# A change to a kernel

A Trainium2 kernel in Tile for eight cores. Each change is traced through the code before it is run; then its result is given, and at the end why.

## The inputs

From the reference program:

~~~python
D_MODEL = 1024
BATCH = 1
SEQ = 512
DEPTH = 2
N_EVEN = (DEPTH + 1) // 2
N_ODD = DEPTH // 2
A_HEADS = 8
A_HEAD_DIM = 64
IDX_HEADS = 4
IDX_DIM = 64
TOPK_MAX = 256
Q_BLOCK = 128
B_HEADS = 4
B_DK = 64
B_DV = 128
GLA_RANK = 16
GLA_TAU = 16.0
GLA_CHUNK = 64
C_WIDTH = D_MODEL
CONV_WIDTH = 31
REL_BUCKETS = 32
REL_MAX_EXACT = 16
REL_MAX_DIST = 128
EPS = 1e-6
A_W = A_HEADS * A_HEAD_DIM
B_KW = B_HEADS * B_DK
B_VW = B_HEADS * B_DV
EVEN_SPLIT = [A_W, A_W, A_W, A_W,
              IDX_HEADS * IDX_DIM, IDX_DIM, IDX_HEADS,
              B_KW, B_KW, B_VW, B_VW, GLA_RANK]
EVEN_COLS = int(sum(EVEN_SPLIT))
ODD_SPLIT = [C_WIDTH, C_WIDTH, C_WIDTH]
ODD_COLS = int(sum(ODD_SPLIT))
MIX_W = A_W + B_VW
kernel_name = "hybrid_dsa_gla_conformer_block"
_drawn_inputs = setup_float32
def setup_float32(seed: int = 0) -> dict:
    key = jax.random.key(0)
    ks = jax.random.split(key, 20)
    f32 = jnp.float32
    nrm = lambda k, shape, s: jax.random.normal(k, shape, f32) * s
    return {
        "x": nrm(ks[0], (BATCH, SEQ, D_MODEL), 1.0),
        "rel_bias": nrm(ks[1], (REL_BUCKETS, A_HEADS), 0.5),
        "norm_even": 1.0 + nrm(ks[2], (N_EVEN, D_MODEL), 0.02),
        "w_in_even": nrm(ks[3], (N_EVEN, D_MODEL, EVEN_COLS), D_MODEL ** -0.5),
        "w_gla_lr": nrm(ks[4], (N_EVEN, GLA_RANK, B_KW), GLA_RANK ** -0.5),
        "b_gla_lr": nrm(ks[5], (N_EVEN, B_KW), 0.1),
        "gla_norm": 1.0 + nrm(ks[6], (N_EVEN, B_DV), 0.02),
        "w_out_even": nrm(ks[7], (N_EVEN, MIX_W, D_MODEL), MIX_W ** -0.5),
        "norm_odd": 1.0 + nrm(ks[8], (N_ODD, D_MODEL), 0.02),
        "w_in_odd": nrm(ks[9], (N_ODD, D_MODEL, ODD_COLS), D_MODEL ** -0.5),
        "conv_w": nrm(ks[10], (N_ODD, CONV_WIDTH, C_WIDTH), CONV_WIDTH ** -0.5),
        "conv_b": nrm(ks[11], (N_ODD, C_WIDTH), 0.02),
        "conv_ln_g": 1.0 + nrm(ks[12], (N_ODD, C_WIDTH), 0.02),
        "conv_ln_b": nrm(ks[13], (N_ODD, C_WIDTH), 0.02),
        "w_out_odd": nrm(ks[14], (N_ODD, C_WIDTH, D_MODEL), C_WIDTH ** -0.5),
        "norm_f": 1.0 + nrm(ks[15], (D_MODEL,), 0.02),
    }
def setup_float32(seed=0):
    import zlib
    import numpy as np
    out = dict(_drawn_inputs(seed))
    spreads = {}
    factors = {'norm_even': 2.949,
     'b_gla_lr': 2.97,
     'gla_norm': 6.568,
     'norm_odd': 6.336,
     'conv_b': 4.409,
     'conv_ln_g': 7.643,
     'conv_ln_b': 8.0,
     'norm_f': 2.864}
    for name, (base, spread) in spreads.items():
        noise = np.random.default_rng([zlib.crc32(name.encode()), seed]).standard_normal(out[name].shape)
        drawn = base * np.exp(spread * noise) if base else spread * noise
        out[name] = __import__('jax').numpy.asarray(drawn.astype(out[name].dtype))
    for name, factor in factors.items():
        out[name] = (out[name] * factor).astype(out[name].dtype)
    return out
def setup_inputs():
    return {k: jnp.asarray(v).astype(jnp.bfloat16) for k, v in setup_float32(0).items()}
~~~

## The kernel

This version passes the check below.

~~~python
import math
from contextlib import ExitStack
import numpy as np
import ml_dtypes
from concourse import mybir
import concourse.bass as bass
BF = mybir.dt.bfloat16
F32 = mybir.dt.float32
I16 = mybir.dt.int16
AF = mybir.ActivationFunctionType
OP = mybir.AluOpType
AX = mybir.AxisListType
ALL = ("core_a", "core_b", "hbm")
GRP = [list(range(8))]
EPS = 1e-6
NEG = -30000.0
def input_shard_spec():
    return {
        "x": (None, ALL, None),
        "conv_w": (None, None, ALL),
        "conv_b": (None, ALL),
    }
def _bucket(d):
    if d < 16:
        return d
    v = np.float32(np.log(np.float32(d) / np.float32(16))) / np.float32(math.log(8.0)) * np.float32(16)
    return min(16 + int(np.float32(v)), 31)
def _consts():
    cb = np.zeros((128, 343), np.float32)
    for j in range(2):
        cb[64 * j : 64 * j + 64, 0:64] = np.arange(64)[:, None] <= np.arange(64)[None, :]
    for hp in range(4):
        for j in range(2):
            for b in range(16):
                cb[32 * hp + 16 * j + b, 167 + 64 * j + 63 - b] = 1.0
    le = lambda t: -(np.arange(64)[:, None] <= np.asarray(t)[None, :]).astype(np.float32)
    t = np.arange(64)
    mid = np.array([15, 47])
    cb[:64, 64:128] = le(t) - le(mid[t // 32])
    cb[:64, 128:130] = le(mid)
    cb[:64, 130:132] = le([63, 63]) - le(mid)
    cb[:64, 132:134] = le([47, 47]) - le(mid)
    cb[:64, 134:135] = le([63])
    cb[:, 135:167] = np.tile(np.eye(32), (4, 1))
    oh = np.zeros((33, 1024), np.float32)
    for u in range(1024):
        d = 511 - u
        oh[32 if d < 0 else _bucket(d), u] = 1.0
    tab = np.zeros((8, 16), np.float32)
    for c in range(8):
        tab[c, :8] = np.arange(8) < c
        tab[c, 8] = 64 * c
        tab[c, 9] = 64 * c - 320
    b16 = lambda a: a.astype(ml_dtypes.bfloat16)
    return b16(cb), b16(oh), tab
def kernel(tc, ins, outs):
    nc = tc.nc
    V, S, G, T = nc.vector, nc.scalar, nc.gpsimd, nc.tensor
    out = outs[0]
    cb_np, oh_np, tab_np = _consts()
    cb_d = nc.inline_tensor(cb_np, name="kc_bf")
    oh_d = nc.inline_tensor(oh_np, name="kc_oh")
    tab_d = nc.inline_tensor(tab_np, name="kc_tab")
    rdram = nc.dram_tensor("relbias_tab", [8, 1024], BF)
    ET = mybir.EngineType
    def gated(inst, dep):
        tc.add_manual_dep(inst.ins, dep.name, mybir.DependencyInfo(mybir.DependencyClass.Sync, mybir.DependencyReason.DATA), reason="queue order")
    with tc.sbuf_pool(name="sb", bufs=1) as P, tc.sbuf_pool(name="sw", bufs=4) as PW, tc.psum_pool(name="psl", bufs=4) as PL, tc.psum_pool(
        name="psa", bufs=4
    ) as PA, tc.manual_schedule(engines={ET.PE, ET.SP, ET.Activation, ET.DVE, ET.Pool}), ExitStack() as es:
        TAGS = {"junk0": "jk", "junk1": "jk", "junk2": "jk"}
        for a, b in (
            ("xg", "thg"),
            ("xh", "tht"),
            ("rl0", "dc"),
            ("rl1", "dg_"),
            ("bias", "nn"),
            ("cp", "sc"),
            ("oh", "x1"),
            ("rsb", "pay"),
            ("xl", "hn1"),
            ("wgb", "vc"),
            ("az", "ln"),
            ("ez", "thl"),
            ("lz", "sl_"),
            ("nz", "xf"),
        ):
            TAGS[a] = TAGS[b] = "sh_" + a
        def st(shape, dt, name):
            if name in ("wk", "wv", "wq", "wqk", "wvb", "wga"):
                return PW.tile(shape, dt, name=name, tag="w8")
            return P.tile(shape, dt, name=name, tag=TAGS.get(name, name))
        def ps(shape, name, dt=F32):
            return PA.tile(shape, dt, name=name, tag="ps")
        def psl(shape, name, dt=F32):
            return PL.tile(shape, dt, name=name, tag="psl")
        kiA = st([64, 8, 64], F32, "kiA")
        kTA = st([128, 8, 256], BF, "kTA")
        vA = st([128, 4, 512], BF, "vA")
        kvA = st([128, 8, 260], BF, "kvA")
        h1x = [st([128, 8, 128], BF, f"h1{j}") for j in range(4)]
        rA = st([128, 8, 64], F32, "rA")
        rec = st([128, 8, 64], BF, "rec")
        recg = st([128, 8, 64], BF, "recg")
        y0 = st([128, 8, 256], BF, "y0")
        y1 = st([128, 8, 256], BF, "y1")
        RX = dict(kiA=kiA, kTA=kTA, vA=vA, kvA=kvA, rA=rA, rec=rec, recg=recg, y0=y0, y1=y1)
        RX.update({f"h1{j}": t for j, t in enumerate(h1x)})
        cc = es.enter_context(tc.collective(replica_groups=GRP, shared_outs=[t[:] for t in RX.values()], sems=len(RX)))
        SEM = dict(zip(RX, cc.sems))
        mhalf = st([128, 1], F32, "mhalf")
        V.memset(mhalf[:], -0.5)
        epsc = st([128, 1], F32, "epsc")
        V.memset(epsc[:], EPS)
        S.preload_act_table_set("natural_log_exp_and_others")
        x2 = st([128, 512], BF, "x2")
        nc.sync.dma_start(out=x2[0:64, :], in_=ins["x"][0, :, 0:512])
        S.dma_start(out=x2[64:128, :], in_=ins["x"][0, :, 512:1024])
        vecg = st([8, 128], BF, "vecg")
        S.dma_start(out=vecg[:], in_=ins["norm_even"][0].rearrange("(k p) -> k p", p=128))
        we = ins["w_in_even"][0].rearrange("(k p) n -> p k n", p=128)
        wkw = st([128, 8, 68], BF, "wkw")
        nc.sync.dma_start(out=wkw[:], in_=we[:, :, 2304:2372])
        wqi = st([128, 8, 256], BF, "wqi")
        nc.sync.dma_start(out=wqi[:], in_=we[:, :, 2048:2304])
        cb = st([128, 343], BF, "cb")
        S.dma_start(out=cb[:], in_=cb_d[:, :])
        wglr = st([17, 256], BF, "wglr")
        S.dma_start(out=wglr[0:16, :], in_=ins["w_gla_lr"][0])
        S.dma_start(out=wglr[16:17, :], in_=ins["b_gla_lr"][0:1, :])
        dif = st([128, 256], F32, "dif")
        G.iota(dif[:], [[1, 256]], base=0, channel_multiplier=-1, allow_small_or_imprecise_dtypes=True)
        tb = st([128, 256], F32, "tb")
        for u in range(2):
            sl = slice(64 * u, 64 * u + 64)
            G.iota(tb[sl, :], [[1, 256]], base=1 + 256 * u, channel_multiplier=0, allow_small_or_imprecise_dtypes=True)
        G.tensor_scalar(tb[:], tb[:], -(2.0 ** -110), None, OP.mult)
        idt = st([128, 128], BF, "idt")
        wz = st([128, 512], BF, "wz")
        V.memset(wz[:], 0.0)
        V.tensor_scalar(idt[:], dif[:, 0:128], 0.0, None, OP.is_equal)
        ident = idt[:]
        id32 = st([128, 128], F32, "id32")
        V.tensor_scalar(id32[:], dif[:, 0:128], 0.0, None, OP.is_equal)
        pairm = st([128, 2, 64], F32, "pairm")
        V.tensor_tensor(
            pairm[:], id32[:, 0:64].unsqueeze(1).to_broadcast([128, 2, 64]), id32[:, 64:128].unsqueeze(1).to_broadcast([128, 2, 64]), OP.add
        )
        ones32 = st([64, 128], F32, "ones32")
        V.memset(ones32[:], 1.0)
        def spin(n, name):
            p_ = ps([128, 512], "spin" + name)
            for i in range(n):
                T.matmul(p_[:], lhsT=wz[:, 0:128], rhs=wz[:], start=True, stop=True)
        spin(6, "0")
        pid = nc.sync.partition_id()
        tab = st([128, 16], F32, "tab")
        nc.sync.dma_start(out=tab[:], in_=tab_d[bass.ds(pid, 1), :].to_broadcast([128, 16]))
        relb = st([33, 8], BF, "relb")
        V.memset(relb[32:33, :], NEG)
        G.dma_start(out=relb[0:32, :], in_=ins["rel_bias"][:, :])
        oh = st([33, 1024], BF, "oh")
        G.dma_start(out=oh[:], in_=oh_d[:, :])
        i2 = st([128, 2, 2, 64], BF, "i2")
        i2l = i2[:, 0].rearrange("p a c -> p (a c)")
        i2u = i2[:, 1].rearrange("p a c -> p (a c)")
        tri = cb[:, 0:64]
        rev = cb[:, 167:343]
        cum = cb[0:64, 64:135]
        ones_k = st([128, 128], BF, "ones_k")
        V.memset(ones_k[:], 1.0 / 1024.0)
        def rms_scale(ss, name):
            pt = ps([128, 1], name + "_ps")
            T.matmul(pt[:], lhsT=pairm[:].rearrange("p a t -> p (a t)"), rhs=ss[:], start=True, stop=True)
            ms = st([128, 1], F32, name + "_ms")
            V.tensor_scalar(ms[:], pt[:], 1.0 / 1024.0, EPS, OP.mult, OP.add)
            r = st([128, 1], F32, name + "_r")
            G.tensor_tensor(r[:], ms[:], mhalf[:], OP.pow)
            return r
        def col_bcast(col, n, name):
            d = st([n, n], F32, name + "_d")
            V.tensor_scalar(d[:], id32[0:n, 0:n], col, None, OP.mult)
            pt = ps([128, n], name + "_p")
            T.matmul(pt[:], lhsT=ones32[0:n, :], rhs=d[:], start=True, stop=True)
            return pt
        def gcol(v, base):
            return v[:, base : base + 8].rearrange("p (nh j) -> p j nh", nh=2).unsqueeze(3).to_broadcast([128, 4, 2, 64])
        junk0 = st([128, 512], BF, "junk0")
        ss0 = st([128, 1], F32, "ss0")
        S.activation(junk0[:], x2[:], AF.Square, accum_out=ss0[:])
        pt0 = ps([128, 4, 128], "pt0", BF)
        for j in range(4):
            T.transpose(pt0[:, j, :], x2[:, 128 * j : 128 * j + 128], ident)
        spin(1, "z")
        pv = ps([128, 8], "pv", BF)
        T.transpose(pv[:], vecg[:], ident[0:8, 0:8])
        vg = st([128, 8], F32, "vg")
        V.tensor_copy(vg[:], pv[:])
        xg = st([128, 4, 2, 64], F32, "xg")
        V.tensor_tensor(xg[:], pt0[:].rearrange("p j (nh t) -> p j nh t", nh=2), gcol(vg, 0), OP.mult)
        r0 = rms_scale(ss0, "r0")
        spin(3, "a")
        xh = st([128, 4, 2, 64], BF, "xh")
        S.copy(xh[:], xg[:])
        xl = st([128, 4, 2, 64], BF, "xl")
        V.tensor_tensor(xl[:], xg[:], xh[:], OP.subtract)
        pr0 = col_bcast(r0[0:64, :], 64, "r0b")
        rbc = st([128, 64], F32, "rbc")
        S.copy(rbc[:], pr0[:])
        def hk(k):
            return hT[:, k % 4, k // 4, :]
        def proj_T(dst_ps, w, c0, m):
            for k in range(8):
                T.matmul(dst_ps, lhsT=w[:, k, c0 : c0 + m], rhs=hk(k), start=(k == 0), stop=(k == 7))
        def xparts():
            for a, xt in enumerate((xh, xl)):
                for k in range(8):
                    yield a * 8 + k, k, xt[:, k % 4, k // 4, :]
        pki = ps([64, 64], "pki")
        for i, k, xk in xparts():
            T.matmul(pki[:], lhsT=wkw[:, k, 0:64], rhs=xk, start=(i == 0), stop=(i == 15))
        kiT = st([64, 64], F32, "kiT")
        t_ki = V.tensor_tensor(kiT[:], pki[:], rbc[0:64, :], OP.mult).ins
        cc.remote_dma_broadcast_einops(kiA[:], kiT[:], remote_sem=SEM["kiA"], repeat="R p f -> S p R f")
        cc.wait_inc(SEM["kiA"], 16, acquire=[kiA[:]])
        hT = st([128, 4, 2, 64], BF, "hT")
        G.tensor_tensor(
            hT[:].rearrange("p j n t -> p (j n) t"), xg[:].rearrange("p j n t -> p (j n) t"), rbc[:].unsqueeze(1).to_broadcast([128, 8, 64]), OP.mult
        )
        cp = st([128, 256], F32, "cp")
        for u in range(2):
            sl = slice(64 * u, 64 * u + 64)
            V.tensor_scalar(cp[sl, :], dif[sl, :], tab[sl, 8 + u : 9 + u], -1.0e30, OP.is_gt, OP.mult)
        V.tensor_tensor(cp[:], cp[:], tb[:], OP.add)
        pqi = ps([64, 4, 64], "pqi")
        for h in range(4):
            for i, k, xk in xparts():
                T.matmul(pqi[:, h, :], lhsT=wqi[:, k, 64 * h : 64 * h + 64], rhs=xk, start=(i == 0), stop=(i == 15))
        qiT = st([64, 4, 64], F32, "qiT")
        S.copy(qiT[:], pqi[:])
        pw = ps([128, 4], "pw")
        for j in range(2):
            for i, k, xk in xparts():
                T.matmul(pw[64 * j : 64 * j + 64, :], lhsT=xk, rhs=wkw[:, k, 64:68], start=(i == 0), stop=(i == 15))
        wcol = st([128, 4], F32, "wcol")
        V.tensor_copy(wcol[:], pw[:])
        wd = st([128, 2, 64], F32, "wd")
        for pr in range(2):
            for j in range(2):
                sl = slice(64 * j, 64 * j + 64)
                V.tensor_scalar(wd[sl, pr, :], ident[sl, 64 * j : 64 * j + 64], wcol[sl, 2 * pr + j : 2 * pr + j + 1], None, OP.mult)
        def wload(name, c0, dep=None):
            w = st([128, 8, 512], BF, name)
            d = nc.sync.dma_start(out=w[:], in_=we[:, :, c0 : c0 + 512])
            if dep is not None:
                gated(d, dep)
            return w
        wgb = st([128, 8, 528], BF, "wgb")
        nc.sync.dma_start(out=wgb[:], in_=we[:, :, 3396:3924])
        wqk = st([128, 8, 512], BF, "wqk")
        nc.sync.dma_start(out=wqk[:, 0:1], in_=we[:, 0:1, 2372:2884])
        gated(nc.sync.dma_start(out=wqk[:, 1:8], in_=we[:, 1:8, 2372:2884]), t_ki)
        wvb = wload("wvb", 2884)
        wk = wload("wk", 512)
        kif = kiA[:].rearrange("p r t -> p (r t)")
        cum32 = st([64, 71], F32, "cum32")
        G.tensor_copy(cum32[:], cum)
        G.memset(i2[:], 0.0)
        for j in range(2):
            sl = slice(64 * j, 64 * j + 64)
            G.tensor_copy(i2[sl, j], ident[sl, sl].unsqueeze(1).to_broadcast([64, 2, 64]))
        lrT = st([17, 64], BF, "lrT")
        G.memset(lrT[:], 1.0)
        sf = [st([128, 2, 16], F32, f"sf{i}") for i in range(4)]
        for t in sf:
            G.memset(t[:], 0.0)
        plr = ps([16, 64], "plr")
        proj_T(plr[:], wgb, 512, 16)
        S.copy(lrT[0:16, :], plr[:])
        pz = ps([64, 256], "pz")
        rl, psc = [], []
        for pr in range(2):
            pc_ = ps([128, 512], f"psc{pr}")
            T.matmul(pc_[:], lhsT=qiT[:, 2 * pr : 2 * pr + 2, :].rearrange("p h t -> p (h t)"), rhs=kif, start=True, stop=True)
            r = st([128, 512], F32, f"rl{pr}")
            if pr == 0:
                S.activation(r[:], pc_[:], AF.Relu)
            else:
                V.tensor_scalar(r[:], pc_[:], 0.0, None, OP.max)
            rl.append(r)
        T.matmul(pz[:], lhsT=lrT[:], rhs=wglr[:], start=True, stop=True)
        pscore = ps([128, 256], "pscore")
        for pr in range(2):
            for u in range(2):
                T.matmul(
                    pscore[64 * u : 64 * u + 64, :],
                    lhsT=wd[:, pr, :],
                    rhs=rl[pr][:, 256 * u : 256 * u + 256],
                    start=(pr == 0),
                    stop=(pr == 1),
                    skip_group_check=True,
                )
            if pr == 0:
                T.matmul(pscore[:], lhsT=id32[:], rhs=cp[:], start=False, stop=False, skip_group_check=True)
        vec = st([57, 128], BF, "vec")
        G.dma_start(out=vec[0:8, :], in_=ins["norm_odd"][0].rearrange("(k p) -> k p", p=128))
        G.dma_start(out=vec[8:16, :], in_=ins["conv_ln_g"][0].rearrange("(k p) -> k p", p=128))
        G.dma_start(out=vec[16:24, :], in_=ins["conv_ln_b"][0].rearrange("(k p) -> k p", p=128))
        G.dma_start(out=vec[24:25, :], in_=ins["gla_norm"][0:1, :])
        G.dma_start(out=vec[25:26, :], in_=ins["conv_b"][0:1, :])
        G.dma_start(out=vec[26:57, :], in_=ins["conv_w"][0])
        az = st([64, 256], F32, "az")
        S.activation(az[:], pz[:], AF.Abs)
        ez = st([64, 256], F32, "ez")
        S.activation(ez[:], az[:], AF.Exp, scale=-1.0)
        nz = st([64, 256], F32, "nz")
        S.activation(nz[:], pz[:], AF.Relu, scale=-1.0)
        lz = st([64, 256], F32, "lz")
        S.activation(lz[:], ez[:], AF.Ln, bias=1.0)
        work = st([128, 256], F32, "work")
        sc = st([128, 256], F32, "sc")
        srt = st([128, 16, 8], F32, "srt")
        for b in range(16):
            srct = pscore if b == 0 else work
            V.max(srt[:, b, :], srct[:])
            if b < 15:
                V.match_replace(out=work[:], in_to_replace=srt[:, b, :], in_values=srct[:], imm_value=-3.0e38)
            if b == 0:
                S.copy(sc[:], pscore[:])
        srf = srt[:].rearrange("p b e -> p (b e)")
        swp = st([128, 128], F32, "swp")
        V.tensor_copy(swp[0:64, :], srf[64:128, ::-1])
        V.tensor_copy(swp[64:128, :], srf[0:64, ::-1])
        top = st([128, 128], F32, "top")
        V.tensor_tensor(top[:], srf, swp[:], OP.max)
        thr = st([128, 1], F32, "thr")
        V.tensor_reduce(thr[:], top[:], AX.X, OP.min)
        pen = st([128, 256], BF, "pen")
        V.tensor_scalar(pen[:], sc[:], thr[:], NEG, OP.is_lt, OP.mult)
        rsb = st([8, 1024], BF, "rsb")
        for n2 in range(2):
            pr8 = ps([8, 512], f"pr8{n2}")
            T.matmul(pr8[:], lhsT=relb[:], rhs=oh[:, 512 * n2 : 512 * n2 + 512], start=True, stop=True)
            S.copy(rsb[:, 512 * n2 : 512 * n2 + 512], pr8[:])
        wq = wload("wq", 0)
        nc.sync.dma_start(out=rdram[:, :], in_=rsb[:])
        wv = wload("wv", 1024)
        bias = st([128, 560], BF, "bias")
        nc.sync.dma_start(out=bias[:], in_=bass.AP(rdram, pid * (-64) + 448, [[1024, 8], [1, 16], [1, 560]]))
        pbc = ps([128, 2, 71], "pbc")
        for hp in range(2):
            for z, zt in enumerate((nz, lz)):
                T.matmul(pbc[:, hp, :], lhsT=zt[:, 128 * hp : 128 * hp + 128], rhs=cum32[:], start=(z == 0), stop=(z == 1))
        dm = st([128, 2, 64], F32, "dm")
        S.copy(dm[:], pbc[:, :, 0:64])
        dmk = st([128, 2, 64], F32, "dmk")
        G.tensor_scalar(dmk[:], dm[:], -640.0, None, OP.max)
        dmq = st([128, 2, 64], F32, "dmq")
        fex = st([128, 3, 2, 2], F32, "fex")
        S.activation(fex[:].rearrange("p i a s -> p a i s"), pbc[:, :, 64:70].rearrange("p a (i s) -> p a i s", i=3), AF.Exp, scale=1.0 / 16)
        bl = st([128, 2], F32, "bl")
        S.copy(bl[:], pbc[:, :, 70])
        pqk = ps([128, 4, 64], "pqk")
        for i in (2, 3, 0, 1):
            proj_T(pqk[:, i, :], wqk, 128 * i, 128)
        qkb = st([128, 4, 64], F32, "qkb")
        S.copy(qkb[:, 2:4], pqk[:, 2:4])
        e2 = st([128, 2, 2, 32], F32, "e2")
        fl = lambda t: t[:].rearrange("p a s t -> p (a s t)")
        S.activation(fl(e2), dmk[:].rearrange("p a t -> p (a t)"), AF.Exp, scale=-1.0 / 16)
        S.mul(qkb[:, 0:2], pqk[:, 0:2], 0.125)
        pvb = ps([128, 512], "pvb")
        for k in range(8):
            for j in range(2):
                T.matmul(pvb[64 * j : 64 * j + 64, :], lhsT=hk(k), rhs=wvb[:, k, :], start=(k == 0), stop=(k == 7))
        vb = st([128, 512], BF, "vb")
        S.copy(vb[:], pvb[:])
        q1 = st([128, 2, 2, 32], BF, "q1")
        k1 = st([128, 2, 2, 32], BF, "k1")
        G.tensor_tensor(fl(k1), qkb[:, 2:4].rearrange("p a t -> p (a t)"), fl(e2), OP.mult)
        q2 = st([128, 2, 2, 32], BF, "q2")
        k2 = st([128, 2, 2, 32], BF, "k2")
        kB = st([128, 2, 2, 32], BF, "kB")
        def fbc(i):
            return fex[:, i].unsqueeze(3).to_broadcast([128, 2, 2, 32])
        G.tensor_tensor(k2[:], k1[:], fbc(1), OP.mult)
        pgb = ps([128, 256], "pgb")
        for k in range(8):
            for hp in range(2):
                T.matmul(pgb[64 * hp : 64 * hp + 64, :], lhsT=hk(k), rhs=wgb[:, k, 256 * hp : 256 * hp + 256], start=(k == 0), stop=(k == 7))
        pkt = ps([64, 2, 128], "pkt", BF)
        for hp in range(2):
            T.transpose(pkt[:, hp, :], k2[:, hp].rearrange("p s t -> p (s t)"), ident)
        kk = st([64, 2, 128], BF, "kk")
        S.copy(kk[:], pkt[:])
        pkv = ps([128, 2, 128], "pkv")
        for hp in range(2):
            for j in range(2):
                h = 2 * hp + j
                T.matmul(pkv[64 * j : 64 * j + 64, hp, :], lhsT=kk[:, hp, 64 * j : 64 * j + 64], rhs=vb[0:64, 128 * h : 128 * h + 128], start=True, stop=True)
        kvs = st([128, 260], BF, "kvs")
        G.tensor_copy(kvs[:, 256:258], bl[:])
        G.tensor_tensor(kvs[:, 258:260], bl[:], kvs[:, 256:258], OP.subtract)
        G.tensor_scalar(dmq[:], dm[:], 640.0, None, OP.min)
        t_kv = S.copy(kvs[:, 0:256], pkv[:].rearrange("p a e -> p (a e)")).ins
        cc.remote_dma_broadcast_einops(kvA[:], kvs[:], remote_sem=SEM["kvA"], repeat="R p f -> S p R f")
        cc.wait_inc(SEM["kvA"], 16, acquire=[kvA[:]])
        e1 = st([128, 2, 2, 32], F32, "e1")
        S.activation(fl(e1), dmq[:].rearrange("p a t -> p (a t)"), AF.Exp, scale=1.0 / 16)
        S.preload_act_table_set("exp_and_others")
        pk = ps([128, 4, 64], "pk")
        for hp in range(4):
            proj_T(pk[:, hp, :], wk, 128 * hp, 128)
        kT = st([128, 4, 64], BF, "kT")
        t_k = S.copy(kT[:], pk[:]).ins
        cc.remote_dma_broadcast_einops(kTA[:], kT[:].rearrange("p h t -> p (h t)"), remote_sem=SEM["kTA"], repeat="R p f -> S p R f")
        cc.wait_inc(SEM["kTA"], 16, acquire=[kTA[:]])
        pvt = ps([128, 57], "pvt", BF)
        T.transpose(pvt[:], vec[:], ident[0:57, 0:57])
        vt = st([128, 57], F32, "vt")
        S.copy(vt[:], pvt[:])
        gn2 = st([128, 1], F32, "gn2")
        G.tensor_scalar(gn2[:], vt[:, 24:25], 0.5, None, OP.mult)
        wga = wload("wga", 1536, t_k)
        woe = st([128, 8, 1024], BF, "woe")
        def load_woe(kq):
            return nc.sync.dma_start(
                out=woe[:, 2 * kq : 2 * kq + 2], in_=ins["w_out_even"][0, 256 * kq : 256 * kq + 256].rearrange("(k p) n -> p k n", p=128)
            )
        load_woe(2)
        load_woe(3)
        G.tensor_tensor(fl(q1), qkb[:, 0:2].rearrange("p a t -> p (a t)"), fl(e1), OP.mult)
        G.tensor_tensor(kB[:], k1[:], fbc(2), OP.mult)
        G.tensor_tensor(q2[:], q1[:], fbc(0), OP.mult)
        thb = st([128, 256], F32, "thb")
        S.activation(thb[:], pgb[:], AF.Tanh, scale=0.5)
        gbs = st([128, 256], F32, "gbs")
        S.copy(gbs[:], pgb[:])
        gb1 = st([128, 256], F32, "gb1")
        S.activation(gb1[:], thb[:], AF.Identity, bias=1.0)
        spin(2, "k")
        pq = ps([128, 4, 64], "pq")
        for hp in range(4):
            proj_T(pq[:, hp, :], wq, 128 * hp, 128)
        qT = st([128, 4, 64], BF, "qT")
        S.mul(qT[:], pq[:], 0.125)
        lg = [psl([128, 512], f"lg{hp}") for hp in range(4)]
        for a in range(4):
            for hp in range(4):
                sl = slice(32 * hp, 32 * hp + 32)
                T.matmul(
                    lg[hp][:], lhsT=rev[sl, 16 * a : 16 * a + 128], rhs=bias[sl, 16 * a : 16 * a + 512], start=(a == 0), stop=False, skip_group_check=True
                )
        pat = ps([128, 2, 64], "pat")
        for hp in range(2):
            for j in range(2):
                sl = slice(64 * j, 64 * j + 64)
                T.matmul(pat[sl, hp, 0:32], lhsT=k1[sl, hp].rearrange("p s t -> p (s t)"), rhs=q1[sl, hp, 0, :], start=True, stop=True)
                T.matmul(pat[sl, hp, 32:64], lhsT=kB[sl, hp].rearrange("p s t -> p (s t)"), rhs=q1[sl, hp, 1, :], start=True, stop=True)
        at = st([128, 2, 64], BF, "at")
        at0 = st([128, 2, 64], BF, "at0")
        S.copy(at0[:], pat[:])
        G.tensor_tensor(at[:], at0[:], tri.unsqueeze(1).to_broadcast([128, 2, 64]), OP.mult)
        mskb = tab[:, 0:8].unsqueeze(1).to_broadcast([128, 2, 8])
        bla = st([128, 2, 8], F32, "bla")
        kvt = kvA[:, :, 256:260].rearrange("p m (i a) -> p i a m", i=2)
        G.tensor_tensor(bla[:], kvt[:, 0], kvt[:, 1], OP.add)
        G.tensor_tensor(sf[0][:, :, 0:7], bla[:, :, 1:8], mskb[:, :, 1:8], OP.mult)
        for i, d in enumerate((1, 2, 4)):
            G.tensor_tensor(sf[i + 1][:, :, 0:8], sf[i][:, :, 0:8], sf[i][:, :, d : d + 8], OP.add)
        wex = st([128, 2, 8], F32, "wex")
        S.activation(wex[:], sf[3][:, :, 0:8], AF.Exp, scale=1.0 / 16)
        wm = st([128, 8, 2], F32, "wm")
        G.tensor_tensor(wm[:].rearrange("p m a -> p a m"), wex[:], mskb, OP.mult)
        qw = st([128, 8, 2, 64], BF, "qw")
        G.tensor_tensor(
            qw[:],
            q2[:].rearrange("p a s t -> p a (s t)").unsqueeze(1).to_broadcast([128, 8, 2, 64]),
            wm[:].unsqueeze(3).to_broadcast([128, 8, 2, 64]),
            OP.mult,
        )
        wc2 = st([128, 31], F32, "wc2")
        dgw = st([128, 31, 32], BF, "dgw")
        upad = st([128, 30 + 512], BF, "upad")
        gb2 = st([128, 256], F32, "gb2")
        G.tensor_tensor(gb2[:], gb1[:], gbs[:], OP.mult)
        for hp in range(4):
            for j in range(2):
                sl = slice(64 * j, 64 * j + 64)
                T.matmul(
                    lg[hp][sl, :],
                    lhsT=qT[sl, hp, :],
                    rhs=kTA[sl, :, 64 * hp : 64 * hp + 64],
                    start=False,
                    stop=False,
                    skip_group_check=True,
                )
        for hp in range(4):
            T.matmul(lg[hp][:, 0:256], lhsT=i2l, rhs=pen[:], start=False, stop=False, skip_group_check=True)
            T.matmul(lg[hp][:, 256:512], lhsT=i2u, rhs=pen[:], start=False, stop=True, skip_group_check=True)
        sm = st([128, 4], F32, "sm")
        p, mxs = [], []
        for hp in range(4):
            mx = st([128, 1], F32, f"mx{hp}")
            V.tensor_reduce(mx[:], lg[hp][:], AX.X, OP.max, negate=True)
            mxs.append(mx)
            p.append(st([128, 4, 8, 16], BF, f"p{hp}"))
        def att_exp(hp):
            S.activation(p[hp][:], lg[hp][:].rearrange("p (r q s) -> p q r s", r=8, q=4), AF.Exp, bias=mxs[hp][:], accum_out=sm[:, hp : hp + 1])
        att_exp(0)
        att_exp(1)
        pvv = ps([128, 256], "pvv")
        for k in range(8):
            for nh in range(2):
                T.matmul(pvv[64 * nh : 64 * nh + 64, :], lhsT=hk(k), rhs=wv[:, k, 256 * nh : 256 * nh + 256], start=(k == 0), stop=(k == 7))
        vo = st([64, 512], BF, "vo")
        S.copy(vo[:, 0:256], pvv[0:64, :])
        t_v = S.copy(vo[:, 256:512], pvv[64:128, :]).ins
        cc.remote_dma_broadcast_einops(vA[:], vo[:], remote_sem=SEM["vA"], repeat="R (q p) f -> S (R p) q f", sizes={"q": 4, "p": 16})
        cc.wait_inc(SEM["vA"], 16, acquire=[vA[:]])
        pobs = [ps([128, 128], f"pob{j}") for j in range(2)]
        for m in range(-1, 8):
            for h in range(4):
                hp, j = h // 2, h % 2
                sl = slice(64 * j, 64 * j + 64)
                po_ = pobs[j][64 * hp : 64 * hp + 64, :]
                if m < 0:
                    T.matmul(po_, lhsT=at[sl, hp, :], rhs=vb[sl, 128 * h : 128 * h + 128], start=True, stop=False)
                else:
                    T.matmul(po_, lhsT=qw[sl, m, hp, :], rhs=kvA[sl, m, 128 * hp : 128 * hp + 128], start=False, stop=(m == 7))
        sso = st([128, 2], F32, "sso")
        jo = st([128, 128], BF, "jo")
        for j in range(2):
            S.activation(jo[:], pobs[j][:], AF.Square, accum_out=sso[:, j : j + 1])
        mso = st([128, 2], F32, "mso")
        G.tensor_scalar(mso[:], sso[:], 1.0 / 128.0, EPS, OP.mult, OP.add)
        rso = st([128, 2], F32, "rso")
        G.tensor_tensor(rso[:], mso[:], mhalf[:].to_broadcast([128, 2]), OP.pow)
        mix = st([128, 8, 64], BF, "mix")
        att_exp(2)
        att_exp(3)
        G.memset(upad[:, 0:30], 0.0)
        G.tensor_scalar(wc2[:], vt[:, 26:57], 0.5, None, OP.mult)
        G.tensor_tensor(
            dgw[:], cb[:, 135:167].unsqueeze(1).to_broadcast([128, 31, 32]), wc2[:].unsqueeze(2).to_broadcast([128, 31, 32]), OP.mult
        )
        for kq in (0, 1):
            gated(load_woe(kq), t_v)
        wodd = st([128, 3, 8, 128], BF, "wodd")
        wo_src = ins["w_in_odd"][0].rearrange("(k p) n -> p k n", p=128)
        def load_wodd(g3, kk):
            return nc.sync.dma_start(out=wodd[:, g3, kk], in_=wo_src[:, kk, bass.ds(pid * 128 + g3 * 1024, 128)])
        load_wodd(1, slice(0, 8))
        load_wodd(0, slice(0, 8))
        pga = ps([128, 4, 64], "pga")
        for hp in range(4):
            proj_T(pga[:, hp, :], wga, 128 * hp, 128)
        tha = st([128, 4, 64], F32, "tha")
        S.activation(tha[:], pga[:], AF.Tanh, scale=0.5)
        pT = st([128, 4, 4, 128], BF, "pT")
        poa = ps([128, 4, 64], "poa")
        ptp, drs = [], []
        ob = st([128, 256], BF, "ob")
        for hp in range(4):
            if hp == 3:
                for j in range(2):
                    jc = slice(128 * j, 128 * j + 128)
                    V.scalar_tensor_tensor(ob[:, jc], pobs[j][:], rso[:, j : j + 1], gb2[:, jc], OP.mult, OP.mult)
            rs = st([128, 1], F32, f"rs{hp}")
            V.reciprocal(rs[:], sm[:, hp : hp + 1])
            dr = st([128, 128], BF, f"dr{hp}")
            V.tensor_scalar(dr[:], ident, rs[:], None, OP.mult)
            drs.append(dr)
        spin(3, "m")
        for hp in range(4):
            pt_ = psl([128, 4, 128], f"ptp{hp}")
            for q in range(4):
                T.matmul(pt_[:, q, :], lhsT=p[hp][:, q].rearrange("p r s -> p (r s)"), rhs=drs[hp][:], start=True, stop=True)
            (V.tensor_copy if hp == 2 else S.copy)(pT[:, hp], pt_[:])
            if hp == 2:
                pmb = ps([128, 2, 128], "pmb", BF)
                for j in range(2):
                    T.transpose(pmb[:, j, :], ob[:, 128 * j : 128 * j + 128], ident)
                V.tensor_scalar(
                    mix[:, 4:8, :].rearrange("p (a j) t -> p j a t", a=2), pmb[:].rearrange("p j (a t) -> p j a t", a=2), gn2[:], None, OP.mult
                )
        sga = st([128, 4, 64], F32, "sga")
        V.scalar_tensor_tensor(
            sga[:].rearrange("p h t -> p (h t)"), tha[:].rearrange("p h t -> p (h t)"), 1.0, pga[:].rearrange("p h t -> p (h t)"), OP.add, OP.mult
        )
        px1 = [ps([128, 256], "px1a"), psl([128, 256], "px1b")]
        def out0(ks, halves=(0, 1)):
            for k in ks:
                for a in halves:
                    for nh in range(2):
                        c0 = 512 * nh + 256 * a
                        T.matmul(
                            px1[a][64 * nh : 64 * nh + 64, :], lhsT=mix[:, k, :], rhs=woe[:, k, c0 : c0 + 256], start=(k == 4), stop=(k == 3)
                        )
        for hp in range(4):
            if hp == 3:
                out0((4, 5))
            for j in range(2):
                h = 2 * hp + j
                for q in range(4):
                    T.matmul(
                        poa[64 * j : 64 * j + 64, hp, :],
                        lhsT=vA[:, q, 64 * h : 64 * h + 64],
                        rhs=pT[:, hp, q, 64 * j : 64 * j + 64],
                        start=(q == 0),
                        stop=(q == 3),
                    )
        V.scalar_tensor_tensor(mix[:, 0:4, :], poa[:], 0.5, sga[:], OP.mult, OP.mult)
        out0((6, 7))
        out0(range(0, 2))
        out0(range(2, 4), (0,))
        out0(range(2, 4), (1,))
        S.preload_act_table_set("natural_log_exp_and_others")
        def rms_ln(ss, name):
            pt = ps([128, 1], name + "_ps")
            for a in range(2):
                T.matmul(pt[:], lhsT=pairm[:].rearrange("p a t -> p (a t)"), rhs=ss[:, a : a + 1], start=(a == 0), stop=(a == 1))
            l = st([128, 1], F32, name + "_l")
            S.activation(l[:], pt[:], AF.Ln, scale=1.0 / 1024.0, bias=epsc[:])
            r = st([128, 1], F32, name + "_r")
            S.activation(r[:], l[:], AF.Exp, scale=-0.5)
            return r
        x1 = st([128, 512], F32, "x1")
        hn1 = st([128, 512], BF, "hn1")
        ss1 = st([128, 2], F32, "ss1")
        junk1 = st([128, 512], BF, "junk1")
        hs = [slice(0, 256), slice(256, 512)]
        pt1 = ps([128, 4, 128], "pt1", BF)
        h1 = st([128, 4, 2, 64], BF, "h1")
        for a in range(2):
            V.tensor_tensor(hn1[:, hs[a]], px1[a][:], x2[:, hs[a]], OP.add)
            for j in (2 * a, 2 * a + 1):
                T.transpose(pt1[:, j, :], hn1[:, 128 * j : 128 * j + 128], ident)
            S.activation(junk1[:, hs[a]], hn1[:, hs[a]], AF.Square, accum_out=ss1[:, a : a + 1])
        for j in range(4):
            t_h1 = V.tensor_tensor(
                h1[:, j],
                pt1[:, j].rearrange("p (nh t) -> p nh t", nh=2),
                vt[:, 0:8].rearrange("p (nh j) -> p j nh", nh=2)[:, j].unsqueeze(2).to_broadcast([128, 2, 64]),
                OP.mult,
            ).ins
            cc.remote_dma_broadcast_einops(
                h1x[j][:], h1[:, j].rearrange("p n t -> p (n t)"), remote_sem=SEM[f"h1{j}"], repeat="R p f -> S p R f"
            )
        gated(load_wodd(2, slice(0, 4)), t_h1)
        spin(2, "2")
        r1 = rms_ln(ss1, "r1")
        spin(4, "2b")
        S.preload_act_table_set("exp_and_others")
        pr1 = col_bcast(r1[0:64, :], 64, "r1b")
        rb1 = st([128, 64], F32, "rb1")
        t_rb = V.tensor_copy(rb1[:], pr1[:]).ins
        for a in range(2):
            V.tensor_tensor(x1[:, hs[a]], px1[a][:], x2[:, hs[a]], OP.add)
        cc.remote_dma_broadcast_einops(rA[:], rb1[:], remote_sem=SEM["rA"], repeat="R p f -> S p R f")
        cc.wait_inc(SEM["rA"], 16, acquire=[rA[:]])
        for j in range(4):
            cc.wait_inc(SEM[f"h1{j}"], 16, acquire=[h1x[j][:]])
        gated(load_wodd(2, slice(4, 8)), t_rb)
        woo = st([128, 8, 1024], BF, "woo")
        d = nc.sync.dma_start(out=woo[:], in_=ins["w_out_odd"][0].rearrange("(k p) n -> p k n", p=128))
        gated(d, t_rb)
        nf = st([128, 512], BF, "nf")
        for nh in range(2):
            nc.sync.dma_start(
                out=nf[64 * nh : 64 * nh + 64, :],
                in_=ins["norm_f"][nh * 512 : nh * 512 + 512].unsqueeze(0).to_broadcast([64, 512]),
            )
        pp = [psl([128, 512], f"pp{g3}") for g3 in range(3)]
        def pp_mm(g3, j, nh, start, stop):
            T.matmul(
                pp[g3][:], lhsT=wodd[:, g3, 4 * nh + j, :], rhs=h1x[j][:, :, 64 * nh : 64 * nh + 64], start=start, stop=stop
            )
        for g3, j in ((1, 0), (0, 0), (1, 1), (0, 1), (1, 2), (1, 3), (0, 2), (0, 3)):
            for nh in range(2):
                pp_mm(g3, j, nh, j == 0 and nh == 0, j == 3 and nh == 1)
        for j in range(4):
            pp_mm(2, j, 0, j == 0, False)
        pp_mm(2, 0, 1, False, False)
        thg = st([128, 512], F32, "thg")
        tht = st([128, 512], F32, "tht")
        pay = st([128, 8, 64], BF, "pay")
        payg = st([128, 8, 64], BF, "payg")
        rf = rA[:].rearrange("p r t -> p (r t)")
        pr_ = st([128, 512], F32, "pr_")
        for a in range(2):
            V.tensor_tensor(pr_[:, hs[a]], pp[1][:, hs[a]], rf[:, hs[a]], OP.mult)
            S.activation(thg[:, hs[a]], pr_[:, hs[a]], AF.Tanh, scale=0.5)
        for a in range(2):
            V.scalar_tensor_tensor(thg[:, hs[a]], thg[:, hs[a]], 1.0, rf[:, hs[a]], OP.add, OP.mult)
        for a in range(2):
            V.tensor_tensor(upad[:, 30 + 256 * a : 286 + 256 * a], thg[:, hs[a]], pp[0][:, hs[a]], OP.mult)
        pc = [ps([128, 512], f"pc{g}") for g in range(4)]
        vc = st([128, 4, 512], BF, "vc")
        for i in range(31):
            for g in range(4):
                j = i % 4
                T.matmul(
                    pc[g][32 * j : 32 * j + 32, :],
                    lhsT=dgw[32 * g : 32 * g + 32, i, :],
                    rhs=upad[32 * g : 32 * g + 32, i : i + 512],
                    start=(i < 4),
                    stop=(i + 4 > 30),
                    skip_group_check=True,
                )
        pp_mm(2, 1, 1, False, False)
        pp_mm(2, 2, 1, False, False)
        py = [psl([128, 256], f"py{a}") for a in range(2)]
        for a in range(2):
            for g in range(4):
                (V.tensor_copy if g % 2 else S.copy)(vc[:, g, hs[a]], pc[g][:, hs[a]])
            if a == 1:
                pp_mm(2, 3, 1, False, True)
            for g in range(4):
                T.matmul(py[a][32 * g : 32 * g + 32, :], lhsT=cb[:, 135:167], rhs=vc[:, g, hs[a]], start=True, stop=True, skip_group_check=True)
        S.activation(pay[:, 0:4, :], py[0][:].rearrange("p (r t) -> p r t", r=4), AF.Identity, bias=vt[:, 25:26])
        pg_ = st([128, 512], F32, "pg_")
        V.tensor_tensor(pg_[:, hs[0]], pp[2][:, hs[0]], rf[:, hs[0]], OP.mult)
        py1 = py[1][:].rearrange("p (r t) -> p r t", r=4)
        V.tensor_scalar(pay[:, 4:6, :], py1[:, 0:2], vt[:, 25:26], None, OP.add)
        S.activation(pay[:, 6:8, :], py1[:, 2:4], AF.Identity, bias=vt[:, 25:26])
        cc.remote_dma_broadcast_einops(rec[:], pay[:], remote_sem=SEM["rec"], rearrange="R p S f -> S p R f")
        V.tensor_tensor(pg_[:, hs[1]], pp[2][:, hs[1]], rf[:, hs[1]], OP.mult)
        for a in range(2):
            S.activation(tht[:, hs[a]], pg_[:, hs[a]], AF.Tanh, scale=0.5)
        S.preload_act_table_set("natural_log_exp_and_others")
        cc.wait_inc(SEM["rec"], 16, acquire=[rec[:]])
        spin(7, "3")
        pmu = ps([128, 64], "pmu")
        for k in range(8):
            T.matmul(pmu[:], lhsT=ones_k[:], rhs=rec[:, k, :], start=(k == 0), stop=(k == 7))
        spin(4, "4")
        ks = [slice(0, 4), slice(4, 8)]
        def bch(t):
            return t.unsqueeze(1).to_broadcast([128, 4, 64])
        def bcc(c0, a):
            return vt[:, c0 + 4 * a : c0 + 4 * a + 4].unsqueeze(2).to_broadcast([128, 4, 64])
        dc = st([128, 8, 64], F32, "dc")
        dsq = st([128, 8, 64], BF, "dsq")
        pva = ps([128, 64], "pva")
        for a in range(2):
            V.tensor_tensor(dc[:, ks[a]], rec[:, ks[a], :], bch(pmu[:]), OP.subtract)
            S.activation(dsq[:, ks[a]], dc[:, ks[a]], AF.Square)
        V.scalar_tensor_tensor(
            payg[:], tht[:].rearrange("p (r t) -> p r t", r=8), 1.0, pg_[:].rearrange("p (r t) -> p r t", r=8), OP.add, OP.mult
        )
        cc.remote_dma_broadcast_einops(recg[:], payg[:], remote_sem=SEM["recg"], rearrange="R p S f -> S p R f")
        for k in range(8):
            T.matmul(pva[:], lhsT=ones_k[:], rhs=dsq[:, k, :], start=(k == 0), stop=(k == 7))
        lv = st([128, 64], F32, "lv")
        S.activation(lv[:], pva[:], AF.Ln, bias=epsc[:])
        rv = st([128, 64], F32, "rv")
        S.activation(rv[:], lv[:], AF.Exp, scale=-0.5)
        S.preload_act_table_set("exp_and_others")
        spin(7, "5")
        dg_ = st([128, 8, 64], F32, "dg_")
        nn = st([128, 8, 64], F32, "nn")
        ln = st([128, 8, 64], F32, "ln")
        thl = st([128, 8, 64], F32, "thl")
        sl_ = st([128, 8, 64], F32, "sl_")
        f = st([128, 8, 64], BF, "f")
        for a in range(2):
            V.tensor_tensor(dg_[:, ks[a]], dc[:, ks[a]], bcc(8, a), OP.mult)
        pcs = [slice(0, 2), slice(2, 5), slice(5, 8)]
        def pb(t, kk):
            return t.unsqueeze(1).to_broadcast([128, kk.stop - kk.start, 64])
        def ln_piece(kk):
            V.tensor_tensor(nn[:, kk], dg_[:, kk], pb(rv[:], kk), OP.mult)
            V.tensor_tensor(ln[:, kk], nn[:, kk], vt[:, 16 + kk.start : 16 + kk.stop].unsqueeze(2).to_broadcast([128, kk.stop - kk.start, 64]), OP.add)
            S.activation(thl[:, kk], ln[:, kk], AF.Tanh, scale=0.5)
            G.tensor_tensor(sl_[:, kk], ln[:, kk], recg[:, kk, :], OP.mult)
        def f_piece(kk):
            V.scalar_tensor_tensor(f[:, kk], thl[:, kk], 1.0, sl_[:, kk], OP.add, OP.mult)
        cc.wait_inc(SEM["recg"], 16, acquire=[recg[:]])
        ln_piece(pcs[0])
        ln_piece(pcs[1])
        f_piece(pcs[0])
        ln_piece(pcs[2])
        f_piece(pcs[1])
        f_piece(pcs[2])
        S.preload_act_table_set("natural_log_exp_and_others")
        px2 = [ps([128, 256], f"px2{a}") for a in range(2)]
        for ks_, halves in ((range(0, 5), (0, 1)), (range(5, 8), (0,)), (range(5, 8), (1,))):
            for k in ks_:
                for a in halves:
                    for nh in range(2):
                        c0 = 512 * nh + 256 * a
                        T.matmul(px2[a][64 * nh : 64 * nh + 64, :], lhsT=f[:, k, :], rhs=woo[:, k, c0 : c0 + 256], start=(k == 0), stop=(k == 7))
        xf = st([128, 512], F32, "xf")
        ss2 = st([128, 2], F32, "ss2")
        junk2 = st([128, 512], BF, "junk2")
        for a in range(2):
            V.scalar_tensor_tensor(xf[:, hs[a]], px2[a][:], 0.25, x1[:, hs[a]], OP.mult, OP.add)
            S.activation(junk2[:, hs[a]], xf[:, hs[a]], AF.Square, accum_out=ss2[:, a : a + 1])
        xn = st([128, 512], F32, "xn")
        for a in range(2):
            V.tensor_tensor(xn[:, hs[a]], xf[:, hs[a]], nf[:, hs[a]], OP.mult)
        r2 = rms_ln(ss2, "r2")
        yo = st([128, 512], BF, "yo")
        for yr, sem, c0, c1, d0, eng in ((y0, "y0", 0, 128, 0, V), (y0, "y0", 128, 256, 128, V), (y1, "y1", 256, 512, 0, S)):
            if eng is V:
                V.tensor_scalar(yo[:, c0:c1], xn[:, c0:c1], r2[:], None, OP.mult)
            else:
                S.mul(yo[:, c0:c1], xn[:, c0:c1], r2[:])
            cc.remote_dma_broadcast_einops(
                yr[:, :, d0 : d0 + c1 - c0], yo[:, c0:c1], remote_sem=SEM[sem], repeat="R p f -> S p R f"
            )
        ov = out[0].rearrange("(r t) (n a c) -> n a t r c", r=8, n=2, a=2)
        for a, yr in enumerate((y0, y1)):
            cc.wait_inc(SEM[f"y{a}"], 32 if a == 0 else 16, acquire=[yr[:]])
        for a, yr in enumerate((y0, y1)):
            for nh in range(2):
                (nc.sync if nh == 0 else S).dma_start(out=ov[nh, a], in_=yr[64 * nh : 64 * nh + 64])
~~~

## The check

Each version is built for the chip and then run in the instruction-level simulator with its race detector on. The run must end, and the outputs must be finite and agree with the reference within bounds. A version can fail by a data race, a semaphore race, a deadlock, NaN or inf, wrong values, a read of memory that it has not written, or a refusal by the build. The simulator fills memory that was never written with NaN and refuses most reads of bytes that still belong to an earlier tile. Tile gives a tile its slot at its first write; tiles of one tag take their slots in the order in which the code first writes them, while other ready work may be reordered; a deadlock over slots is found when the kernel is built.

## Change 1, to the kernel above

~~~diff
--- before.py
+++ after.py
@@ -423,12 +423,13 @@
         G.tensor_scalar(gn2[:], vt[:, 24:25], 0.5, None, OP.mult)
         wga = wload("wga", 1536, t_k)
         woe = st([128, 8, 1024], BF, "woe")
-        def load_woe(kq):
+        def load_woe(k0, k1):
             return nc.sync.dma_start(
-                out=woe[:, 2 * kq : 2 * kq + 2], in_=ins["w_out_even"][0, 256 * kq : 256 * kq + 256].rearrange("(k p) n -> p k n", p=128)
+                out=woe[:, k0:k1], in_=ins["w_out_even"][0, 128 * k0 : 128 * k1].rearrange("(k p) n -> p k n", p=128)
             )
-        load_woe(2)
-        load_woe(3)
+        load_woe(4, 6)
+        load_woe(6, 8)
+        load_woe(0, 1)
         G.tensor_tensor(fl(q1), qkb[:, 0:2].rearrange("p a t -> p (a t)"), fl(e1), OP.mult)
         G.tensor_tensor(kB[:], k1[:], fbc(2), OP.mult)
         G.tensor_tensor(q2[:], q1[:], fbc(0), OP.mult)
@@ -544,8 +545,8 @@
         G.tensor_tensor(
             dgw[:], cb[:, 135:167].unsqueeze(1).to_broadcast([128, 31, 32]), wc2[:].unsqueeze(2).to_broadcast([128, 31, 32]), OP.mult
         )
-        for kq in (0, 1):
-            gated(load_woe(kq), t_v)
+        for kq in (1, 2, 3):
+            gated(load_woe(kq, kq + 1), t_v)
         wodd = st([128, 3, 8, 128], BF, "wodd")
         wo_src = ins["w_in_odd"][0].rearrange("(k p) n -> p k n", p=128)
         def load_wodd(g3, kk):
@@ -613,8 +614,8 @@
         V.scalar_tensor_tensor(mix[:, 0:4, :], poa[:], 0.5, sga[:], OP.mult, OP.mult)
         out0((6, 7))
         out0(range(0, 2))
-        out0(range(2, 4), (0,))
-        out0(range(2, 4), (1,))
+        out0((2,))
+        out0((3,))
         S.preload_act_table_set("natural_log_exp_and_others")
         def rms_ln(ss, name):
             pt = ps([128, 1], name + "_ps")
@@ -630,27 +631,26 @@
         ss1 = st([128, 2], F32, "ss1")
         junk1 = st([128, 512], BF, "junk1")
         hs = [slice(0, 256), slice(256, 512)]
-        pt1 = ps([128, 4, 128], "pt1", BF)
+        pt1 = [ps([128, 2, 128], "pt1a", BF), psl([128, 2, 128], "pt1b", BF)]
         h1 = st([128, 4, 2, 64], BF, "h1")
         for a in range(2):
             V.tensor_tensor(hn1[:, hs[a]], px1[a][:], x2[:, hs[a]], OP.add)
             for j in (2 * a, 2 * a + 1):
-                T.transpose(pt1[:, j, :], hn1[:, 128 * j : 128 * j + 128], ident)
+                T.transpose(pt1[a][:, j % 2, :], hn1[:, 128 * j : 128 * j + 128], ident)
             S.activation(junk1[:, hs[a]], hn1[:, hs[a]], AF.Square, accum_out=ss1[:, a : a + 1])
         for j in range(4):
             t_h1 = V.tensor_tensor(
                 h1[:, j],
-                pt1[:, j].rearrange("p (nh t) -> p nh t", nh=2),
+                pt1[j // 2][:, j % 2].rearrange("p (nh t) -> p nh t", nh=2),
                 vt[:, 0:8].rearrange("p (nh j) -> p j nh", nh=2)[:, j].unsqueeze(2).to_broadcast([128, 2, 64]),
                 OP.mult,
             ).ins
             cc.remote_dma_broadcast_einops(
                 h1x[j][:], h1[:, j].rearrange("p n t -> p (n t)"), remote_sem=SEM[f"h1{j}"], repeat="R p f -> S p R f"
             )
-        gated(load_wodd(2, slice(0, 4)), t_h1)
         spin(2, "2")
         r1 = rms_ln(ss1, "r1")
-        spin(4, "2b")
+        spin(3, "2b")
         S.preload_act_table_set("exp_and_others")
         pr1 = col_bcast(r1[0:64, :], 64, "r1b")
         rb1 = st([128, 64], F32, "rb1")
@@ -661,6 +661,7 @@
         cc.wait_inc(SEM["rA"], 16, acquire=[rA[:]])
         for j in range(4):
             cc.wait_inc(SEM[f"h1{j}"], 16, acquire=[h1x[j][:]])
+        gated(load_wodd(2, slice(0, 4)), t_rb)
         gated(load_wodd(2, slice(4, 8)), t_rb)
         woo = st([128, 8, 1024], BF, "woo")
         d = nc.sync.dma_start(out=woo[:], in_=ins["w_out_odd"][0].rearrange("(k p) n -> p k n", p=128))
@@ -676,12 +677,11 @@
             T.matmul(
                 pp[g3][:], lhsT=wodd[:, g3, 4 * nh + j, :], rhs=h1x[j][:, :, 64 * nh : 64 * nh + 64], start=start, stop=stop
             )
-        for g3, j in ((1, 0), (0, 0), (1, 1), (0, 1), (1, 2), (1, 3), (0, 2), (0, 3)):
+        for g3, j in ((1, 0), (0, 0), (1, 1), (1, 2), (1, 3), (0, 1), (0, 2), (0, 3)):
             for nh in range(2):
                 pp_mm(g3, j, nh, j == 0 and nh == 0, j == 3 and nh == 1)
         for j in range(4):
             pp_mm(2, j, 0, j == 0, False)
-        pp_mm(2, 0, 1, False, False)
         thg = st([128, 512], F32, "thg")
         tht = st([128, 512], F32, "tht")
         pay = st([128, 8, 64], BF, "pay")
@@ -708,22 +708,21 @@
                     stop=(i + 4 > 30),
                     skip_group_check=True,
                 )
+        pp_mm(2, 0, 1, False, False)
         pp_mm(2, 1, 1, False, False)
-        pp_mm(2, 2, 1, False, False)
         py = [psl([128, 256], f"py{a}") for a in range(2)]
         for a in range(2):
             for g in range(4):
                 (V.tensor_copy if g % 2 else S.copy)(vc[:, g, hs[a]], pc[g][:, hs[a]])
             if a == 1:
+                pp_mm(2, 2, 1, False, False)
                 pp_mm(2, 3, 1, False, True)
             for g in range(4):
                 T.matmul(py[a][32 * g : 32 * g + 32, :], lhsT=cb[:, 135:167], rhs=vc[:, g, hs[a]], start=True, stop=True, skip_group_check=True)
         S.activation(pay[:, 0:4, :], py[0][:].rearrange("p (r t) -> p r t", r=4), AF.Identity, bias=vt[:, 25:26])
         pg_ = st([128, 512], F32, "pg_")
         V.tensor_tensor(pg_[:, hs[0]], pp[2][:, hs[0]], rf[:, hs[0]], OP.mult)
-        py1 = py[1][:].rearrange("p (r t) -> p r t", r=4)
-        V.tensor_scalar(pay[:, 4:6, :], py1[:, 0:2], vt[:, 25:26], None, OP.add)
-        S.activation(pay[:, 6:8, :], py1[:, 2:4], AF.Identity, bias=vt[:, 25:26])
+        V.tensor_scalar(pay[:, 4:8, :], py[1][:].rearrange("p (r t) -> p r t", r=4), vt[:, 25:26], None, OP.add)
         cc.remote_dma_broadcast_einops(rec[:], pay[:], remote_sem=SEM["rec"], rearrange="R p S f -> S p R f")
         V.tensor_tensor(pg_[:, hs[1]], pp[2][:, hs[1]], rf[:, hs[1]], OP.mult)
         for a in range(2):
@@ -769,18 +768,17 @@
         pcs = [slice(0, 2), slice(2, 5), slice(5, 8)]
         def pb(t, kk):
             return t.unsqueeze(1).to_broadcast([128, kk.stop - kk.start, 64])
-        def ln_piece(kk):
+        for kk in pcs:
             V.tensor_tensor(nn[:, kk], dg_[:, kk], pb(rv[:], kk), OP.mult)
+        for i, kk in enumerate(pcs):
             V.tensor_tensor(ln[:, kk], nn[:, kk], vt[:, 16 + kk.start : 16 + kk.stop].unsqueeze(2).to_broadcast([128, kk.stop - kk.start, 64]), OP.add)
             S.activation(thl[:, kk], ln[:, kk], AF.Tanh, scale=0.5)
-            G.tensor_tensor(sl_[:, kk], ln[:, kk], recg[:, kk, :], OP.mult)
+            if i < 2:
+                G.tensor_tensor(sl_[:, kk], ln[:, kk], recg[:, kk, :], OP.mult)
         def f_piece(kk):
             V.scalar_tensor_tensor(f[:, kk], thl[:, kk], 1.0, sl_[:, kk], OP.add, OP.mult)
-        cc.wait_inc(SEM["recg"], 16, acquire=[recg[:]])
-        ln_piece(pcs[0])
-        ln_piece(pcs[1])
         f_piece(pcs[0])
-        ln_piece(pcs[2])
+        V.tensor_tensor(sl_[:, pcs[2]], ln[:, pcs[2]], recg[:, pcs[2], :], OP.mult)
         f_piece(pcs[1])
         f_piece(pcs[2])
         S.preload_act_table_set("natural_log_exp_and_others")
~~~

### Trace

1. The hunks, in the diff's order.
 - `load_woe(k0, k1)` takes block bounds. Blocks 4:6, 6:8 and 0:1 of `woe` load early.
 - Blocks 1, 2 and 3 of `woe` load as single blocks gated on `t_v`.
 - The last `out0` calls become `out0((2,))` and `out0((3,))`, on `px1`.
 - `pt1` splits into `pt1a` (pool `psa`) and `pt1b` (pool `psl`). The transposes and `h1` reads are re-indexed, and `load_wodd(2, slice(0, 4))` moves behind `t_rb`. `spin(4, "2b")` becomes 3.
 - The `pp` matmul order changes, and `pp_mm(2, 0, 1, ...)` and `pp_mm(2, 2, 1, ...)` move later.
 - The second half of `pay` is written by one V instruction on `pay[:, 4:8, :]`.
 - `ln_piece` is unrolled and the third `sl_` piece moves to V. The line `cc.wait_inc(SEM["recg"], 16, acquire=[recg[:]])` is among the removed lines.

2. Does every block of `woe` get loaded once, before its read? The calls give 4:6, 6:8, 0:1, then 1:2, 2:3, 3:4, so all eight blocks are covered without overlap. For `load_woe(0, 1)` the source is rows 0:128, rearranged to `[128, 1, 1024]`, and the destination is `woe[:, 0:1]`; the shapes match. `out0` reads `woe[:, k, ...]` through the tile, so its dependency on each DMA is tracked. `t_v` is defined before the gated calls. This closes.

3. Is the `px1` accumulation still whole? `start=(k == 4)` and `stop=(k == 3)`. The order is 4, 5, 6, 7, 0, 1, 2, 3 for each half and each `nh`. Half 0 and half 1 lie in different tiles, and `nh` selects partitions 0:64 or 64:128, which are different quadrants. The Trainium skill's PSUM page clears bits per bank and quadrant, so the interleaved starts do not clear each other. `hn1` reads after k = 3 in both halves. This closes.

4. The split `pt1`: a = 0 transposes j = 0, 1 into `pt1[0][:, 0]` and `[:, 1]`; a = 1 transposes j = 2, 3 into `pt1[1][:, 0]` and `[:, 1]`. The reads use `pt1[j // 2][:, j % 2]`, the same places. Each tile is 2·128·2 = 512 bytes, within one bank. Each transpose writes an even contiguous count of bf16 elements from a 4-byte boundary.

5. Can the extra `psl` tile deadlock the four slots? First writes run `lg0..3`, `ptp0..3`, `px1b`, `pt1b`, then `pp1`, `pp0`, `pp2`, then `py0`, `py1`. Label the slots of `px1b`, `pt1b`, `pp1`, `pp0` as s0 to s3.
 - `pp2` needs a freed slot: `px1b` is last read by the `x1` adds on V, and those follow `rb1`, before any `pp` work in V order, and wait on no `pp` matmul. `pt1b` is freed still earlier by `h1` j = 3.
 - `py0` takes the other of those two slots.
 - `py1` needs `pp1` or `pp0` finished. `pp1` is last read for `pr_`, and `pp0` for `upad`, both ahead of the convolution that precedes `py`.
 - `pp2` stays live through `pg_`, beside `py0` and `py1`; that is three tiles.
 No cycle appears. In `psa`, `pt1a` takes the place that `pt1` had.

6. `load_wodd(2, slice(0, 4))` gated on `t_rb`: `t_rb` is a V copy of `pr1`, which depends on `r1` and not on any `wodd` block. The readers `pp_mm(2, j, 0)` with j = 0..3 come later in program order and use blocks 0..3. The next DMA on SP waits for the same `t_rb`. No cycle.

7. The `pp` groups. Group 1 runs j = 0, 1, 2, 3 with both `nh`; start at (0, 0), stop at (3, 1). Group 0 does the same in order 0, 1, 2, 3. Group 2 runs j = 0..3 with nh = 0, start at j = 0, then nh = 1 with j = 0, 1 after the convolution, and j = 2, 3 inside `if a == 1`, stop at j = 3. All eight products are present once. `pg_` reads `pp[2]` after the last. The `pc` copies at a = 1 do not wait on those matmuls. This closes.

8. The single `pay` instruction: `py[1]` as `[128, 4, 64]` fits `pay[:, 4:8, :]`. It has one PSUM tensor input, a `[128, 1]` F32 scalar from `vt`, and a bf16 SBUF output, legal on V. The broadcast of `pay` follows in program order.

9. The tail arithmetic. The three `nn` pieces cover 0:2, 2:5, 5:8, and then `ln` and `thl` cover the same. G writes `sl_[:, 0:2]` and `sl_[:, 2:5]` for i = 0, 1; V writes `sl_[:, 5:8]` before `f_piece(pcs[2])`. Every piece of `sl_` is written once before its read. V's inputs `ln` and `recg` both start at partition 0, so the two-SBUF-input quadrant hazard does not arise.

10. Who orders the bytes of `recg`? They arrive by `cc.remote_dma_broadcast_einops(recg[:], payg[:], remote_sem=SEM["recg"], ...)`, issued on all eight cores; each core's `recg` receives blocks from its peers. In the kernel before the change, `cc.wait_inc(SEM["recg"], 16, acquire=[recg[:]])` stood before `ln_piece(pcs[0])`. That line is removed, and no added line waits on `SEM["recg"]`. The reads `G.tensor_tensor(sl_[:, kk], ln[:, kk], recg[:, kk, :], OP.mult)` and V's `recg[:, pcs[2], :]` both remain.

11. Could another wait cover it? `SEM["rec"]` reaches 16 from the `pay` broadcasts, while each core sends `payg` later, after its own `rec` wait, since V's `dc` pieces, which read `rec`, come first. `SEM["rec"]` therefore says nothing about `payg`. The `y0` and `y1` waits come after the reads of `recg`. The local dependency chain through `payg` orders at most this core's own send, not the arrival from seven other cores. The Trainium skill's DMA page says that the data has landed only once the full increment has been seen on the completion semaphore, and here nothing looks at it. Elapsed time in `pva`, `lv`, `rv` and `ln` is not an order.

12. How does it show? The remote write into `recg` and the read by G or V on the receiving core are unordered on every schedule, which a race detector reports. If the reads run early, the symptom would be a read of never-written memory, a secondary symptom. A builder objection to an unacquired shared buffer or an unwaited semaphore is possible, but the printed lines do not show such a check.

13. Ranking: the earlier hunks close. The certain fault is the dropped `recg` wait, with peer writes racing `sl_`'s reads in all three pieces. The forecast is a failure by a data race on `recg`, with a never-written read as the nearest alternative.

Verdict before the run: it fails with a data race (chance of passing: 3 in 100).

### Result

The version failed with a data race.

~~~text
concourse.bass_interp.WorkerRaceCondition: Worker process crashed during simulation: 1 (exit code 1), 2 (exit code 1), 3 (exit code 1), 5 (exit code 1), 6 (exit code 1), 7 (exit code 1), 8 (exit code 1)
Worker 1 raised bass_rust.RaceCondition: Multi-core race on recg_118: prior op issued by core 0, current op issued by core 0 (detected on core 0)
READ(recg_118) without proper synchronization with prior op WRITE(recg_118) that updates collective_6_88 to 2, but this READ only waited on collective_6_88 >= 0.
Prior Instruction I-1287 :  PL RemoteDMABroadcastHostgenTriggerAnt wait:S[DVE_88]>=104 out=[dt.bfloat16@recg_118_set:[[512, 128], [1, 512]]] in=[dt.bfloat16@payg_1086_set:[[512, 128], [1, 512]]] contiguous_bytes=128 remote_sem=107 remote_sem_name=collective_6_88 local_sem_update=SyncUpdate(sync_type='semaphore', id=137, ant_name='DMAHOSTGEN3_88', update_mode='sem-add-imm', update_value=16, update_reg=None) src_stride_d=128 src_stride_i=262144 src_stride_j=0 dst_stride_s=128 dst_stride_i=262144 dst_stride_j=0 dim_i=128 dim_j=1 dst_shared=False cce=0 cce_dtype=0 replica_group_size=8 port_peer_on [cut]
Current Instruction I-1322 :  PL TensorTensor wait:S[DVE_88]>=110 out=[dt.float32@sl__1313_set:[[512, 128], [1, 128]]] in=[dt.float32@ln_1311_set:[[512, 128], [1, 128]], dt.bfloat16@recg_118_set:[[512, 128], [1, 128]]] op=AluOpType.mult  update:S[Pool_88]++1 layer=timed_kernel
Prior Instruction Traceback:
File "kernel.py", line 751, in kernel
cc.remote_dma_broadcast_einops(recg[:], payg[:], remote_sem=SEM["recg"], rearrange="R p S f -> S p R f")
E
~~~

## Trying a fix

Step 10 found this fault. The message fits it: the G multiply I-1322 reads recg_118 having waited only for collective_6_88 >= 0, while the push I-1287 of payg raises that semaphore to 2, the first of eight senders' shares of 16. The removed cc.wait_inc declaration has to return before the first recg read.

~~~diff
--- before.py
+++ after.py
@@ -771,4 +771,5 @@
         for kk in pcs:
             V.tensor_tensor(nn[:, kk], dg_[:, kk], pb(rv[:], kk), OP.mult)
+        cc.wait_inc(SEM["recg"], 16, acquire=[recg[:]])
         for i, kk in enumerate(pcs):
             V.tensor_tensor(ln[:, kk], nn[:, kk], vt[:, 16 + kk.start : 16 + kk.stop].unsqueeze(2).to_broadcast([128, kk.stop - kk.start, 64]), OP.add)
~~~

With 16 announced on SEM["recg"] before the loop, both G reads and the V read of recg wait for all eight senders' 2 each. The wait holds no engine by itself, and payg's send depends on none of these reads, so no cycle arises. The split pt1, the psl slot order and the reordered pp matmuls have not yet been shown clean by a run that reached its end; they trace clean and weigh little. Chance of passing: 90 in 100.

The patched version passed the check.

The run confirms that the declared 16 on `SEM["recg"]` orders the G and V reads after the eight pushes, so the fault is cured. The patch gives up nothing of the change: the split loops and the third `sl_` piece on V stay. The other hunks passed together, none tested alone, and the patched version was not run on a chip.

## Why change 1 failed

What decides is the rule for shared buffers, settled from the tools' source: `cc.wait_inc` executes nothing by default, and this core's later reads of a buffer in `acquire=` wait for the count only because it is declared. Before the change, the line ahead of `ln_piece(pcs[0])` protected all three reads; the change drops it, and no other declaration names `recg`.

A chip could be harmed too: the printed code lets `sl_` be computed from blocks that have not arrived, giving stale or garbage values (not run).

The trace in hindsight. Step 10 decided it, and step 11 rightly excluded `SEM["rec"]` and the later `y0` and `y1` waits. The result settles the doubt of step 12 about a builder objection: the program was built and simulated, and the race was reported. The reported pair is core 0's own push and its own read, so not even the landing of this core's own block is ordered before the read. The never-written read named in step 12 did not show, since the run stopped at the race. The patched version, which adds the wait and nothing else, passed; that supports the closing of the other hunks together, not each alone.

To carry over. When a helper holding or surrounding a `wait_inc` is unrolled, check that each buffer filled by a remote push still has a `wait_inc` with that buffer in `acquire=` before its first read, with the full count.
